# A change to a kernel

A Trainium2 kernel in raw Bass. Each change is traced through the code before it is run; then its result is given, and at the end why.

## The inputs

From the reference program:

~~~python
D_MODEL = 2048
BATCH = 1
SEQ = 256
DEPTH = 1
EPS = 1e-6
D_MIX = D_MODEL
RET_HEADS = 8
RET_DV = D_MIX // (2 * RET_HEADS)
RET_DK = RET_DV // 2
RET_CHUNK = 128
RET_W = RET_HEADS * RET_DV
NSA_HEADS = 8
NSA_GROUPS = 2
NSA_HPG = NSA_HEADS // NSA_GROUPS
NSA_DH = D_MIX // (2 * NSA_HEADS)
NSA_W = NSA_HEADS * NSA_DH
KV_W = NSA_GROUPS * NSA_DH
CMP_LEN = 32
CMP_STRIDE = 16
CMP_HIDDEN = 2 * NSA_DH
SEL_BLOCK = 64
SEL_TOPK = 16
SEL_QCHUNK = 32
WINDOW = 512
WIN_QBLOCK = 128
N_BUCKETS = 32
MAX_DISTANCE = 128
PEER_HEADS = 8
PEER_NKEYS = 128
PEER_N = PEER_NKEYS * PEER_NKEYS
PEER_DQ = 256
PEER_TOPK = 16
PEER_TOKCHUNK = 128
SPLITS = (RET_HEADS * RET_DK, RET_HEADS * RET_DK, RET_W, RET_W, NSA_W, 6 * KV_W, 3 * NSA_HEADS)
IN_COLS = 2 * RET_HEADS * RET_DK + 2 * RET_W + NSA_W + 6 * KV_W + 3 * NSA_HEADS
kernel_name = 'hybrid_retnet_nsa_peer'
_drawn_inputs = setup_inputs
def setup_inputs(seed: int = 0) -> dict:
    key = jax.random.key(seed)
    ks = jax.random.split(key, 16)
    nrm = jax.random.normal
    f32 = jnp.float32
    return {
        'x': nrm(ks[0], (BATCH, SEQ, D_MODEL), f32),
        'norm1_g': 1.0 + 0.02 * nrm(ks[1], (DEPTH, D_MODEL), f32),
        'w_in': nrm(ks[2], (DEPTH, D_MODEL, IN_COLS), f32) * D_MODEL ** -0.5,
        'rel_bias': 0.5 * nrm(ks[3], (N_BUCKETS, NSA_HEADS), f32),
        'ret_gn_g': 1.0 + 0.02 * nrm(ks[4], (DEPTH, RET_W), f32),
        'cmp_pe': 0.2 * nrm(ks[5], (DEPTH, 2, CMP_LEN, NSA_DH), f32),
        'cmp_w1': nrm(ks[6], (DEPTH, 2, CMP_LEN * NSA_DH, CMP_HIDDEN), f32) * (CMP_LEN * NSA_DH) ** -0.5,
        'cmp_w2': nrm(ks[7], (DEPTH, 2, CMP_HIDDEN, NSA_DH), f32) * CMP_HIDDEN ** -0.5,
        'nsa_out_g': 1.0 + 0.02 * nrm(ks[8], (DEPTH, NSA_W), f32),
        'w_out': nrm(ks[9], (DEPTH, D_MIX, D_MODEL), f32) * D_MIX ** -0.5,
        'norm2_g': 1.0 + 0.02 * nrm(ks[10], (DEPTH, D_MODEL), f32),
        'peer_wq': nrm(ks[11], (DEPTH, D_MODEL, PEER_HEADS * PEER_DQ), f32) * D_MODEL ** -0.5,
        'peer_subkeys': nrm(ks[12], (DEPTH, 2, PEER_NKEYS, PEER_DQ // 2), f32) * (PEER_DQ // 2) ** -0.5,
        'peer_u': nrm(ks[13], (DEPTH, PEER_N, D_MODEL), f32) * D_MODEL ** -0.5,
        'peer_v': 0.5 * nrm(ks[14], (DEPTH, PEER_N, D_MODEL), f32),
        'norm_f_g': 1.0 + 0.02 * nrm(ks[15], (D_MODEL,), f32),
    }
def setup_inputs(seed=0):
    import zlib
    import numpy as np
    out = dict(_drawn_inputs(seed))
    spreads = {}
    factors = {}
    for name, (base, spread) in spreads.items():
        noise = np.random.default_rng([zlib.crc32(name.encode()), seed]).standard_normal(out[name].shape)
        drawn = base * np.exp(spread * noise) if base else spread * noise
        out[name] = __import__('jax').numpy.asarray(drawn.astype(out[name].dtype))
    for name, factor in factors.items():
        out[name] = (out[name] * factor).astype(out[name].dtype)
    return out
~~~

## The kernel

This version passes the check below. Parts that the changes do not touch are left out, as marked.

~~~python
import math
from contextlib import ExitStack
import concourse.bass as bass
import numpy as np
from concourse import mybir
F32 = mybir.dt.float32
F32R = mybir.dt.float32r
U32 = mybir.dt.uint32
ALU = mybir.AluOpType
ACT = mybir.ActivationFunctionType
AX = mybir.AxisListType
P = 128
T = 256
D = 2048
KT = D // P
EPS = 1e-6
RET_HEADS, RET_DK = 8, 64
# ... lines 18 to 22 left out
N_BUCKETS, MAX_DISTANCE = 32, 128
# ... lines 24 to 29 left out
RAW = 4
PAIRS = 8
M_OUT1, M_OUT2, M_WQ, M_PEER = 44, 52, 60, 76
HALF = NKEYS // 2
# ... lines 34 to 36 left out
SPLIT_0 = m_v(0)
SPREAD_AT = 24
REST_COLS = 192
TD = 192
# ... lines 41 to 43 left out
GROUP = 4
ROUTED = 32
GATE_BLOCKS, BATCHES = HALF - ROUTED, TD // 8
GATED_EARLY = ROUTED
# ... lines 48 to 88 left out
WINDOWS_W = (PER_GROUP - 1) * CMP_STRIDE + P
def window_at(w): return 256 - CMP_STRIDE * (w - 8) - (CMP_LEN - 1)
def last_window(g): return min(PER_GROUP * g + PER_GROUP, WINDOWS) - 1
def constants():
# ... lines 93 to 97 left out
    half = RET_DK // 2
# ... lines 99 to 119 left out
    for g in range(4):
        part = far[0:N_BUCKETS, window_at(last_window(g)):][:, 0:WINDOWS_W]
        windows[N_BUCKETS * g:N_BUCKETS * (g + 1), 0:part.shape[1]] = part
    return base, mid, decay, onehots, windows
MID_W = 3 * NSA_HEADS + 2 * T + NSA_HEADS + 2 * CPAD
def build(nc, a, out):
    with ExitStack() as ctx:
        def sb(name, shape, dt=F32):
            return ctx.enter_context(nc.sbuf_tensor(name, shape, dt))
        def sem(name):
            return ctx.enter_context(nc.semaphore(name))
        bank = [ctx.enter_context(nc.psum_tensor(f"bank{b}", [P, 512], F32)) for b in range(8)]
        def at(name, words, shape, dt=F32):
            return nc.alloc_sbuf_tensor_at(name, shape, dt, offset=SBUF_0 + 4 * words)
        raw = at("raw", 0, [P, RAW, D])
        hi = at("hi", 8192, [P, 2, D], F32R)
        lo = at("lo", 12288, [P, 2, D], F32R)
# ... lines 137 to 145 left out
        xr = at("xr", 22528, [P, KT, 2 * TD], F32R)
        gs = at("gs", 45056, [P, 2, 2048])
        wm = at("wm", 49152, [P, 2, 2 * TD], F32R)
# ... lines 149 to 159 left out
        xn_last = at("xn_last", 52712, [P, 2, TD])
# ... lines 161 to 230 left out
        hidden = arena[:, 0:HALF * TD]
        rows_dram = nc.dram_tensor("bias_rows", (NSA_HEADS, P, BIAS_W), F32, kind="Internal").ap()
        res_dram = nc.dram_tensor("residual", (P, 4096), F32, kind="Internal").ap()
        gate_dram = nc.dram_tensor("gate_matrix", (STORED_GROUPS, P, TD, GROUP_J), F32, kind="Internal").ap()
        raw_loaded = [sem(f"raw_loaded{s}") for s in range(RAW)]
        hi_ready, lo_ready, block_done, cmp_done, acc_evacuated = (
            sem(s) for s in ("hi_ready", "lo_ready", "block_done", "cmp_done", "acc_evacuated"))
        x_loaded = [sem(f"x_loaded{x}") for x in range(4)]
        bias_in_loaded, windows_loaded, gains_loaded, base_loaded, wg_loaded, mid_loaded, decay_loaded, xres_loaded = (
            sem(s) for s in ("bias_in_loaded", "windows_loaded", "gains_loaded", "base_loaded", "wg_loaded", "mid_loaded", "decay_loaded", "xres_loaded"))
        consts_ready, act_hi_ready, act_lo_ready, sq_ready, ss_ready, log_ready, rstd_ready, xn_ready, sq_summed, sq_step, unscaled = (
            sem(s) for s in ("consts_ready", "act_hi_ready", "act_lo_ready", "sq_ready", "ss_ready", "log_ready", "rstd_ready", "xn_ready",
                             "sq_summed", "sq_step", "unscaled"))
        rows_ready, rows_copied, rows_stored, bias_loaded, cbias_ready, cbias_copied = (
            sem(s) for s in ("rows_ready", "rows_copied", "rows_stored", "bias_loaded", "cbias_ready", "cbias_copied"))
        wg_hi_ready, wg_lo_ready, gate_acc, gate_scaled, gate_turned, gate_exp, gate_step, gate_ready = (
            sem(s) for s in ("wg_hi_ready", "wg_lo_ready", "gate_acc", "gate_scaled", "gate_turned", "gate_exp", "gate_step", "gate_ready"))
        blk_ready, parts_copied, hid_turned, hid_ready, kc_acc, kc_copied, zeroed, wide_ready, vc_acc, vch_ready, v_turned, v_copied = (
            sem(s) for s in ("blk_ready", "parts_copied", "hid_turned", "hid_ready", "kc_acc", "kc_copied", "zeroed", "wide_ready", "vc_acc", "vch_ready",
                             "v_turned", "v_copied"))
        cs_acc, cstep, cexp, pc_ready, pcT_acc, pcT_copied = (
            sem(s) for s in ("cs_acc", "cstep", "cexp", "pc_ready", "pcT_acc", "pcT_copied"))
        s_acc, s_biased, s_max, s_nmax, p_exp, p_rec, p_coef, p_ready, pT_acc, pT_copied, pv_done, o_copied = (
            sem(s) for s in ("s_acc", "s_biased", "s_max", "s_nmax", "p_exp", "p_rec", "p_coef", "p_ready", "pT_acc",
                             "pT_copied", "pv_done", "o_copied"))
        halves_swapped, rot_sin, rot_cos, rotated, rv_turned, rv_copied, rv_summed, rv_centred = (
            sem(s) for s in ("halves_swapped", "rot_sin", "rot_cos", "rotated", "rv_turned", "rv_copied", "rv_summed", "rv_centred"))
        osq_ready, oss_acc, olog, orstd, mixed = (sem(s) for s in ("osq_ready", "oss_acc", "olog", "orstd", "mixed"))
        r_acc, r_decayed, y_acc, y_copied, ysq_ready, yss_acc, ylog, yrstd, silu_ready, ynorm = (
            sem(s) for s in ("r_acc", "r_decayed", "y_acc", "y_copied", "ysq_ready", "yss_acc", "ylog",
                             "yrstd", "silu_ready", "ynorm"))
        res_stored, q_scores, q_copied, route, route_exp, choices_ready, ch_turned, ch_copied = (
            sem(s) for s in ("res_stored", "q_scores", "q_copied", "route", "route_exp", "choices_ready", "ch_turned", "ch_copied"))
        exp_due, sparse_spread, acc_begun, xs_ready, picked_ready, pairs_loaded = (
            sem(s) for s in ("exp_due", "sparse_spread", "acc_begun", "xs_ready", "picked_ready", "pairs_loaded"))
# ... lines 266 to 274 stand in the diff
            sem(s) for s in ("onehots_ready", "gate_rows", "gate_evac", "res_loaded"))
        gate_stored = [sem(f"gate_stored{s}") for s in range(2)]
        gate_loaded = [sem(f"gate_loaded{s}") for s in range(2)]
        gated, wm_hi, wm_lo, half_kept, sums_done, fin_sq, fin_sum, fin_log, fin_rstd, fin_ready, gf_loaded, out_stored = (
            sem(s) for s in ("gated", "wm_hi", "wm_lo", "half_kept", "sums_done", "fin_sq", "fin_sum", "fin_log", "fin_rstd",
                             "fin_ready", "gf_loaded", "out_stored"))
# ... lines 281 to 287 left out
        def _(sp):
            def load(src, n):
                sp.dma_start(raw[:, n % RAW, :], src).then_inc(raw_loaded[n % RAW], 16)
            def load_after(src, m, s):
                sp.wait_ge(hi_ready, m + 1)
                sp.wait_ge(lo_ready, m + 1)
                sp.dma_start(raw[:, s, :], src).then_inc(raw_loaded[s], 16)
# ... lines 295 to 314 left out
            with sp.Fori(1, 4) as lap:
                for r in range(2):
                    load_after(a["w_in"][2 * lap + (PAIRS + r)], 2 * lap + (PAIRS - 2 + r), 2 * r)
                    sp.wait_ge(cmp_done, 2 * lap + (r - 1))
                    sp.dma_start(raw[:, 2 * r + 1, :], a["cmp_w1"][2 * lap + r]).then_inc(raw_loaded[2 * r + 1], 16)
            for s in range(RAW):
                if s % 2:
                    sp.wait_ge(cmp_done, 7 + s // 2)
                    sp.dma_start(raw[:, s, :], a["w_in"][16 + s]).then_inc(raw_loaded[s], 16)
                else:
                    load_after(a["w_in"][16 + s], 14 + s // 2, s)
            with sp.Fori(5, W_IN_TILES // RAW) as lap:
                for s in range(RAW):
                    load_after(a["w_in"][RAW * lap + s], RAW * lap + (s - RAW), s)
# ... lines 329 to 333 left out
            with sp.Fori(1, KT // RAW) as lap:
                for s in range(RAW):
                    load_after(a["w_out"][RAW * lap + s], RAW * lap + (M_OUT1 - RAW + s), s)
            with sp.Fori(0, KT // RAW) as lap:
                for s in range(RAW):
                    load_after(a["wq"][RAW * lap + s], RAW * lap + (M_WQ - RAW + s), s)
            def load_after_block(src, done, s):
                sp.wait_ge(block_done, done)
                sp.dma_start(raw[:, s, :], src).then_inc(raw_loaded[s], 16)
            def load_after_v(src, done, s):
                sp.wait_ge(v_lo_ready, done)
                sp.dma_start(raw[:, s, :], src).then_inc(raw_loaded[s], 16)
            for half in range(2):
# ... lines 347 to 353 stand in the diff
                    with sp.Fori(1, HALF // RAW) as lap:
                        for s in range(RAW):
                            load_after_block(a["u"][RAW * lap + s], RAW * lap + (m_u(0) - RAW + s + 1), s)
                def load_v(mv, s):
# ... lines 358 to 364 stand in the diff
                first = 0 if half == 0 else HALF // GROUP_J - GATED_EARLY // GROUP_J
                for q in range(early):
                    for r in range(GROUP_J):
                        load_v(GROUP_J * q + r, r % RAW)
                        if half == 0 and q == 0 and r == 3:
                            sp.wait_ge(gate_rows, BATCHES)
                            sp.wait_ge(res_stored, 16)
                            sp.dma_start(res_back[:, :], res_dram).then_inc(res_loaded, 16)
                    if q == 1:
                        for s in range(2):
                            sp.wait_ge(gate_stored[s], 16 * (TD // 32))
# ... lines 376 to 384 left out
            sp.wait_ge(block_done, m_v(1) + 8)
# ... lines 386 to 400 left out
        def _(pool):
# ... lines 402 to 404 left out
            pool.wait_ge(block_done, PAIRS)
            for part in range(2):
                first = P * (1 - part)
                skew = bass.AP(tensor=rows_dram.tensor, offset=P - 1 + first,
                               ap=[[BIAS_W - 1, P], [P * BIAS_W, NSA_HEADS], [1, P * (part + 1)]])
                pool.dma_start(bias[:, :, P * part:P * part + P * (part + 1)], skew).then_inc(bias_loaded, 16)
            pool.wait_ge(acc_evacuated, RK + 4)
# ... lines 412 to 415 left out
            pool.wait_ge(acc_evacuated, M_WQ)
            pool.dma_start(res_dram, res).then_inc(res_stored, 16)
            pool.wait_ge(picked_ready, 1)
            for part in range(2):
                pool.dma_start(pairs[TS * part:TS * (part + 1), :, :],
                               picked[TS:P, :, PAIR_TILES * part:PAIR_TILES * (part + 1)]).then_inc(pairs_loaded, 16)
# ... lines 422 to 436 left out
            for b in range(PAIRS_LISTED, 4 * HALF):
# ... lines 438 to 445 left out
                if ahead:
                    pool.wait_ge(block_done, M_PEER + b - 1 - GATHER_LEAD)
# ... lines 448 to 452 left out
        def _(pe):
# ... lines 454 to 458 left out
            def weights_block(m, s, others=0, act_count=0, grain=4, x=act, beside=None):
                pe.wait_ge(hi_ready, m + 1)
                pe.wait_ge(lo_ready, m + 1)
                if not (isinstance(m, int) and m < 2):
                    pe.wait_ge(acc_evacuated, m - (others + 1))
                for k in range(KT):
# ... lines 465 to 467 left out
                    w = slice(k * P, (k + 1) * P)
                    last = product(bank[s % 2][:, 0:T], hi[:, s % 2, w], lo[:, s % 2, w], x[:, k, 0:T], x[:, k, T:2 * T],
                                   k == 0, k == KT - 1)
                    if k == KT - 1:
                        last.then_inc(block_done, 1)
                    if beside:
                        beside(k)
            def w_out_block(m, s, k0, act_count=0):
                pe.wait_ge(hi_ready, m + 1)
                pe.wait_ge(lo_ready, m + 1)
                pe.wait_ge(acc_evacuated, m - 1)
                for f in range(2):
                    for k in range(8):
# ... lines 481 to 483 left out
                        w = slice((8 * f + k) * P, (8 * f + k + 1) * P)
                        last = product(bank[s % 2][:, f * T:(f + 1) * T], hi[:, s % 2, w], lo[:, s % 2, w],
                                       act[:, k0 + k, 0:T], act[:, k0 + k, T:2 * T], k == 0, k == 7)
                last.then_inc(block_done, 1)
            rows = N_BUCKETS + 1
            pe.wait_ge(windows_loaded, 32)
            for x in range(PER_GROUP):
                for g in range(4):
                    w = PER_GROUP * g + x
                    if w < WINDOWS:
                        z, part = window_at(w) - window_at(last_window(g)), slice(N_BUCKETS * g, N_BUCKETS * (g + 1))
                        last = mm(bank[3 + g][:, x * 8:x * 8 + 8], windows[part, z:z + P], rb_groups[part, :], start=True, stop=True)
# ... lines 496 to 509 left out
            for k in range(KT):
                mm(bank[7][0:48, T:2 * T], wg_r[:, k, 0:48], act[:, k, 0:T], start=(k == 0), stop=False, skip_group_check=True)
                last = mm(bank[7][0:24, T:2 * T], wg_r[:, k, 0:24], act[:, k, T:2 * T], start=False, stop=(k == KT - 1),
                          skip_group_check=True)
# ... lines 514 to 524 left out
            for j in range(8):
# ... lines 526 to 528 left out
                for l in range(8):
                    at, x = (CMP_LEN * kind + 8 * q + l) * 30, 32 * (l % 4)
                    last = mm(bank[7][x:x + 30, 2 * P * kind:2 * P * (kind + 1)], blk_flat[:, at:at + 30],
                              raw[:, slot, l * 2 * P:(l + 1) * 2 * P], start=(q == 0 and l < 4), stop=(q == 3 and l >= 4),
                              skip_group_check=True)
# ... lines 534 to 593 left out
            def r_scores(h):
                part = slice(RET_DK * (h % 2), RET_DK * (h % 2 + 1))
                q, k, dst = tile(RQ + h // 2)[part, :], tile(RK + h // 2)[part, :], bank[2 + h % 2]
# ... lines 597 to 672 left out
            weights_block(M_WQ, 0, act_count=KT + 6, grain=2, x=h_parts)
# ... lines 674 to 680 left out
            for s in range(1, RAW):
                weights_block(M_WQ + s, s, x=h_parts)
            with pe.Fori(1, KT // RAW) as lap:
                for s in range(RAW):
                    weights_block(RAW * lap + (M_WQ + s), s, x=h_parts)
            def u_block(r, s):
                pe.wait_ge(raw_loaded[s], (r - s) * (16 // RAW) + 16 * ((m_u(0) + 8) // RAW + 1))
                pe.wait_ge(acc_evacuated, r + (M_PEER - 1))
                for k in range(KT):
                    last = mm(bank[s % 2][:, 0:TD], raw[:, s, k * P:(k + 1) * P], xn[:, k, 0:TD], start=(k == 0), stop=(k == KT - 1))
                last.then_inc(block_done, 1)
            def u_split_block(r, s, opening=False):
                if opening:
                    pe.wait_ge(half_kept, r + 1)
                    pe.wait_ge(xr_lo, KT)
# ... lines 696 to 711 stand in the diff
                u_block(r, r)
                if r == 0:
                    pe.wait_ge(decay_loaded, 32)
                    pe.wait_ge(acc_evacuated, M_PEER)
                    for x in range(8):
                        tt, g0 = 1 - x // 4, 4 * (x % 4)
# ... lines 718 to 723 left out
                if r == 1:
                    pe.wait_ge(acc_begun, 4)
                    for c in range(4):
                        for j in range(4):
                            k = 4 * c + j
                            for part in range(2):
                                last = mm(bank[4 + c][TS * part:TS * (part + 1), j * P:(j + 1) * P], xn[:, k, TD:T], ident,
                                          start=True, stop=True)
                    last.then_inc(sparse_spread, 1)
                if r == 0:
                    pe.wait_ge(q_copied, 6)
                    for c in range(4):
                        if c == 2:
                            pe.wait_ge(q_copied, 8)
                        for j in range(4):
                            k = 4 * c + j
                            for part in range(2):
                                last = mm(bank[(4, 5, 2, 3)[c]][TS * part:TS * (part + 1), j * P:(j + 1) * P],
                                          res[:, k * T + TD:(k + 1) * T], ident, start=True, stop=True)
                        last.then_inc(sparse_spread, 1)
            with pe.Fori(1, ROUTED // RAW) as lap:
                for s in range(RAW):
                    u_block(RAW * lap + s, s)
# ... lines 747 to 764 left out
            for half in range(2):
                if half:
                    for r in range(RAW):
                        u_split_block(r, r, opening=(r < 2))
                    with pe.Fori(1, HALF // RAW) as lap:
                        for s in range(RAW):
                            u_split_block(RAW * lap + s, s)
                else:
                    pe.wait_ge(gate_evac, BATCHES)
                    pe.wait_ge(gate_applied, BATCHES)
                def v_block(mv, s, opening=False, closing=False):
                    pe.wait_ge(wm_hi, mv + (HALF * half + 1))
# ... lines 777 to 821 stand in the diff
                        if dc % 2 == 0:
                            pe.wait_ge(fold_even, dc // 2 + 1)
                            pe.wait_ge(fold_odd, dc // 2 + 1)
                        last = mm(bank[4 + dc // 2][TS * (dc % 2):TS * (dc % 2 + 1), :], fold_rows, fold_in[:, dc * 512:(dc + 1) * 512],
                                  start=True, stop=True)
                    last.then_inc(folded, 1)
                for s in range(RAW):
                    v_block(s, s, opening=(s == 0))
                if half == 0:
                    pe.wait_ge(res_loaded, 16)
                    for dc in range(4):
                        for j in range(4):
                            k = 4 * dc + j
                            mm(bank[dc][:, j * P:(j + 1) * P], res_back[:, k * T:k * T + P],
                               ident, start=False, stop=False, skip_group_check=True)
                    for dc in range(4):
                        for j in range(4):
                            k, x = 4 * dc + j, j % 2
                            last = mm(bank[4 + dc][TS * x:TS * (x + 1), j * P:(j + 1) * P], res_back[:, k * T + P:k * T + TD],
                                      ident, start=False, stop=False, skip_group_check=True)
                    last.then_inc(res_added, 1)
                with pe.Fori(1, HALF // RAW - 1) as lap:
                    for s in range(RAW):
                        v_block(RAW * lap + s, s)
                for s in range(RAW):
                    v_block(HALF - RAW + s, s, closing=(s == RAW - 1))
# ... lines 848 to 852 left out
        def _(ac):
            do = nc.scalar.activation
            def round_block(m, s, raw_slot, laps):
                ac.wait_ge(raw_loaded[raw_slot], 16 * laps)
                if not (isinstance(m, int) and m < 2):
                    ac.wait_ge(block_done, m - 1)
                do(hi[:, s % 2, :], raw[:, raw_slot, :], ACT.Copy).then_inc(hi_ready, 1)
# ... lines 860 to 862 left out
            def round_lap(m, lap, s, base_lap):
                ac.wait_ge(raw_loaded[s], 16 * lap + 16 * base_lap)
                ac.wait_ge(block_done, m - 1)
                do(hi[:, s % 2, :], raw[:, s, :], ACT.Copy).then_inc(hi_ready, 1)
# ... lines 867 to 879 left out
            for k in range(KT):
                if k % 4 == 0:
                    ac.wait_ge(x_loaded[k // 4], 16)
                do(act[:, k, 0:T], hT[:, k * T:(k + 1) * T], ACT.Copy, scale=g1[:, k:k + 1]).then_inc(act_hi_ready, 1)
            for m in range(1, PAIRS):
# ... lines 885 to 887 left out
                if m == 2:
# ... lines 889 to 891 left out
                    do(head_rows, bank[2][0:NSA_HEADS, 0:BIAS_W], ACT.Copy).then_inc(rows_copied, 1)
                    ac.wait_ge(wg_loaded, 16)
                    do(wg_r[:, :, 0:24], wg, ACT.Copy).then_inc(wg_hi_ready, 1)
# ... lines 895 to 902 left out
            with ac.Fori(0, 4) as lap:
                for r in range(2):
                    ac.wait_ge(raw_loaded[2 * r], 16 * lap + 16 * (PAIRS // RAW + 1))
                    ac.wait_ge(block_done, 2 * lap + (PAIRS + r - 1))
                    do(hi[:, r, :], raw[:, 2 * r, :], ACT.Copy).then_inc(hi_ready, 1)
# ... lines 908 to 911 left out
            for x in range(0, P, 32):
                do(hid_parts[x:x + 30, :], bank[7][x:x + 30, :], ACT.Copy).then_inc(parts_copied, 1)
# ... lines 914 to 917 left out
            do(kc[:, 0:30], bank[4][:, 0:30], ACT.Copy).then_inc(kc_copied, 1)
            ac.wait_ge(cbias_copied, 7)
            for tt in range(2):
                ac.wait_ge(v_turned, tt + 1)
                do(v_tok[:, tt, :], bank[2 + tt][:, :], ACT.Copy).then_inc(v_copied, 1)
# ... lines 923 to 930 left out
            def copy_pT(u):
# ... lines 932 to 934 left out
                do(ptw[:, u % 2, :], bank[4 + u % 2][:, 0:3 * P], ACT.Copy).then_inc(pT_copied, 1)
            def copy_o(h):
                ac.wait_ge(pv_done, 2 * h + 2)
                do(tile(NQ + h), bank[6 + h % 2][:, 0:T], ACT.Copy).then_inc(o_copied, 1)
            for m in range(UNIT0, M_OUT2):
                round_static(m)
                if m == M_OUT1:
                    ac.wait_ge(mixed, 8)
                    ac.wait_ge(block_done, W_IN_TILES)
                    for k in range(0, 8, 2):
                        do(act[:, 8 + k:10 + k, 0:T], tile(NQ + k, 2).rearrange("p (k t) -> p k t", k=2), ACT.Copy).then_inc(act_hi_ready, 1)
# ... lines 946 to 949 left out
                if m == UNIT0 + 1:
                    ac.wait_ge(pcT_acc, 1)
                    do(pcT, bank[7][:, 0:T], ACT.Copy).then_inc(pcT_copied, 1)
# ... lines 953 to 962 left out
                if m in (TURN_V + 1, TURN_V + 2):
                    ac.wait_ge(rot_sin, 4)
                    for half in range(2):
                        tt = m - TURN_V - 1
                        ac.wait_ge(rv_turned, 2 * tt + half + 1)
                        do(rv_tok[:, tt, half * 512:(half + 1) * 512], bank[4 + half][:, :], ACT.Copy).then_inc(rv_copied, 1)
# ... lines 969 to 976 left out
                if 0 <= i < 4:
                    for h in (2 * i, 2 * i + 1):
                        ac.wait_ge(y_acc, h + 1)
                        do(tile(RV + h), bank[4 + h % 2][:, 0:T], ACT.Copy).then_inc(y_copied, 1)
# ... lines 981 to 983 left out
                if i == 1:
                    ac.wait_ge(acc_evacuated, W_IN_TILES)
# ... lines 986 to 994 left out
                if i == 7:
                    ac.wait_ge(ynorm, 16)
                    do(act[:, 0:8, 0:T], tile(RV, 8).rearrange("p (k t) -> p k t", k=8), ACT.Copy).then_inc(act_hi_ready, 1)
            nc.scalar.preload_act_table_set("natural_log_exp_and_others")
            def round_h(c):
                for k in (2 * c, 2 * c + 1):
                    last = do(h_parts[:, k, 0:T], res[:, k * T:(k + 1) * T], ACT.Copy, scale=g2[:, k:k + 1])
# ... lines 1002 to 1004 left out
            for c in range(8):
                round_static(M_OUT2 + c)
                if c:
                    ac.wait_ge(acc_evacuated, M_OUT2 + c)
                    round_h(c - 1)
                    square_h(c - 1)
            round_static(M_WQ)
            ac.wait_ge(acc_evacuated, M_WQ)
            round_h(7)
            round_static(M_WQ + 1)
# ... lines 1015 to 1017 left out
            for s in range(2, RAW):
                round_static(M_WQ + s)
            with ac.Fori(1, KT // RAW) as lap:
                for s in range(RAW):
                    round_lap(RAW * lap + (M_WQ + s), lap, s, (M_WQ + 8) // RAW + 1)
            def hidden_block(r):
                ac.wait_ge(block_done, m_u(0) + r + 1)
                do(hidden[:, r * TD:(r + 1) * TD], bank[r % 2][:, 0:TD], ACT.Gelu_apprx_tanh).then_inc(acc_evacuated, 1)
            def hidden_gelu(r):
                ac.wait_ge(u_summed, r + 1)
                cols = hidden[:, r * TD:(r + 1) * TD]
                do(cols, cols, ACT.Gelu_apprx_tanh).then_inc(acc_evacuated, 1)
            def pair_gelus(b):
                for q in gelus_at(b):
                    ac.wait_ge(dots_ready, GROUP * (q + 1))
                    cols = hcol[:, GROUP * q:GROUP * (q + 1)]
                    do(cols, cols, ACT.Gelu_apprx_tanh).then_inc(hcol_ready, 1)
            for x in range(8):
                ac.wait_ge(q_scores, x + 1)
                do(sc[:, 1 - x // 4, 4 * (x % 4):4 * (x % 4) + 4, :].rearrange("p g k -> p (g k)"),
                   bank[2 + x % 6][:, :], ACT.Copy).then_inc(q_copied, 1)
            for c in range(4):
                ac.wait_ge(sparse_spread, c + 1)
                do(acc[:, c * 512:(c + 1) * 512], bank[(4, 5, 2, 3)[c]][:, :], ACT.Copy, scale=0.5).then_inc(acc_begun, 1)
            ac.wait_ge(res_stored, 16)
            hidden_block(0)
            ac.wait_ge(sparse_spread, 5)
            for c in range(4):
                do(xs[:, c * 512:(c + 1) * 512], bank[4 + c][:, :], ACT.Copy).then_inc(xs_ready, 1)
# ... lines 1047 to 1059 stand in the diff
                    ac.wait_ge(wm_lo, SPREAD_AT - 1)
                if k >= 5:
                    ac.wait_ge(xr_lo, min(k, math.ceil(1.5 * k - 6.5)))
                src = xn_last[:, k - KT + 2, :] if k >= KT - 2 else xn[:, k, 0:TD]
                do(xr[:, k, 0:TD], src, ACT.Copy).then_inc(xr_hi, 1)
            def gate_copy(b):
# ... lines 1066 to 1068 left out
                for x in range(2):
                    dst = gs[:, b // 2 % 2, 0:STORED_GROUPS * 16 * GROUP_J].rearrange("p (g t j) -> p t g j", g=STORED_GROUPS, t=16)
                    t0 = 8 * (b % 2) + 4 * x
                    late = bank[4 + 2 * (b % 2) + x][:, :].rearrange("p (t n) -> p t n", t=4)[:, :, GATED_EARLY:NKEYS]
                    last = do(dst[:, t0:t0 + 4, :, :], late.rearrange("p t (g j) -> p t g j", j=GROUP_J), ACT.Copy)
                last.then_inc(gate_evac, 1)
            def round_gated(half, mv):
                weights = hidden[:, mv * TD:(mv + 1) * TD]
# ... lines 1077 to 1082 stand in the diff
                    round_split(0)
                    ac.wait_ge(gate_applied, BATCHES)
                    round_gated(0, 0)
                hidden_block(r)
                pair_gelus(r)
                if r == EXP_SPARSE or r == EXP_DENSE:
# ... lines 1089 to 1091 left out
                if r == ROUTED:
                    ac.wait_ge(ch_turned, 1)
                    for part in range(3):
                        do(choiceT[:, part, :], bank[2 + part // 2][:, (part % 2) * T:(part % 2 + 1) * T], ACT.Copy).then_inc(ch_copied, 1)
                if ROUTED + 2 <= r < ROUTED + 2 + BATCHES:
                    gate_copy(r - ROUTED - 2)
            for half in range(2):
# ... lines 1099 to 1116 left out
                        do(squares[0:TS, 0:D], fin_third, ACT.Square, accum_out=small[0:TS, 8:9]).then_inc(fin_sq, 1)
                        ac.wait_ge(fin_sq, 1)
                        rsqrt(small[0:TS, 8:9], small[0:TS, 9:10], D, fin_log, fin_rstd, 1, rows=TS)
                if half == 0:
                    round_split(HALF)
                    for x in range(2):
# ... lines 1123 to 1129 stand in the diff
            for dc in (0, 2):
                ac.wait_ge(sums_done, dc + 2)
                do(fold_in[:, dc * 512:(dc + 1) * 512], bank[4 + dc][:, :], ACT.Copy).then_inc(fold_even, 1)
            for dc in range(2):
                ac.wait_ge(fin_added, dc + 1)
                square(fin_first[:, dc * 512:(dc + 1) * 512], dc)
            ac.wait_ge(sums_done, 8)
            square(bank[2][:, :], 2)
            ac.wait_ge(block_done, m_v(1) + HALF)
# ... lines 1139 to 1147 left out
        def _(dv):
            vec = nc.vector
            def rest_block(m, s, raw_slot):
                dv.wait_ge(hi_ready, m + 1)
                vec.tensor_tensor(lo[:, s % 2, :], raw[:, raw_slot, :], hi[:, s % 2, :].bitcast(F32), ALU.subtract).then_inc(lo_ready, 1)
            def rest_static(m):
                rest_block(m, m, raw_at(m) % RAW)
            def rest_act(hi_count, k0, k1, src):
                dv.wait_ge(act_hi_ready, hi_count)
                vec.tensor_tensor(act[:, k0:k1, T:2 * T], src, act[:, k0:k1, 0:T].bitcast(F32), ALU.subtract).then_inc(act_lo_ready, 1)
            def scaled(m, s, dst):
                dv.wait_ge(block_done, m + 1)
                vec.tensor_tensor(dst, bank[s % 2][:, 0:T], rstd[:, :], ALU.mult).then_inc(acc_evacuated, 1)
# ... lines 1161 to 1164 left out
            for k in range(KT):
# ... lines 1166 to 1168 left out
                vec.scalar_tensor_tensor(out=act[:, k, T:2 * T], in0=hT[:, k * T:(k + 1) * T], scalar=g1[:, k:k + 1],
                                         in1=act[:, k, 0:T].bitcast(F32), op0=ALU.mult, op1=ALU.subtract).then_inc(act_lo_ready, 1)
            def unscaled_block(m):
                dv.wait_ge(block_done, m + 1)
                vec.tensor_copy(tile(m), bank[m % 2][:, 0:T]).then_inc(acc_evacuated, 1)
            for m in range(1, PAIRS):
# ... lines 1175 to 1183 left out
                if m == 4:
                    dv.wait_ge(rstd_ready, 1)
                    scaled(2, 2, tile(2))
                    dv.wait_ge(acc_evacuated, 2)
# ... lines 1188 to 1194 left out
                if m == 3:
                    dv.wait_ge(wg_loaded, 16)
                    dv.wait_ge(wg_hi_ready, 1)
                    vec.tensor_tensor(wg_r[:, :, 24:48], wg, wg_r[:, :, 0:24].bitcast(F32), ALU.subtract).then_inc(wg_lo_ready, 1)
# ... lines 1199 to 1211 left out
                if m == 7:
# ... lines 1213 to 1216 left out
                    for tt in range(2):
                        for g in range(4):
                            w0, w1 = max(PER_GROUP * g, 8 * (1 - tt)), min(last_window(g) + 1, 8 * (1 - tt) + NCMP)
                            if w0 < w1:
                                seen_at = slice(w0 - 8 * (1 - tt), w1 - 8 * (1 - tt))
# ... lines 1222 to 1225 left out
                    for kind in range(2):
                        for g in range(GROUPS):
                            dv.wait_ge(acc_evacuated, (KC, VC)[kind] + g + 1)
                            rows_of = tile((KC, VC)[kind] + g).rearrange("p (c l) -> p l c", l=CMP_STRIDE)
                            for lh in range(2):
                                ls = slice(16 * lh, 16 * lh + 16)
# ... lines 1232 to 1234 left out
            with dv.Fori(0, 4) as lap:
                for r in range(2):
                    rest_block(2 * lap + (PAIRS + r), r, 2 * r)
                    scaled(2 * lap + (PAIRS + r - 1), r - 1, proj[:, bass.ds(2 * T * lap + (PAIRS + r - 1) * T, T)])
# ... lines 1239 to 1319 left out
            def add_residual(m, s, where):
                dv.wait_ge(block_done, m + 1)
                vec.tensor_tensor(where, bank[s % 2][:, :], where, ALU.add).then_inc(acc_evacuated, 1)
# ... lines 1323 to 1383 left out
            def rest_h(c):
                dv.wait_ge(act_hi_ready, KT + 6 + c)
                for k in (2 * c, 2 * c + 1):
                    last = vec.scalar_tensor_tensor(out=h_parts[:, k, T:2 * T], in0=res[:, k * T:(k + 1) * T], scalar=g2[:, k:k + 1],
                                                    in1=h_parts[:, k, 0:T].bitcast(F32), op0=ALU.mult, op1=ALU.subtract)
# ... lines 1389 to 1409 left out
            for s in range(1, RAW):
                rest_static(M_WQ + s)
                if s == 1:
                    dv.wait_ge(rstd_ready, 2)
                scaled(M_WQ + s - 1, s - 1, qT[:, (s - 1) * T:s * T])
                normalise((0, 5, 10)[s - 1], (5, 10, KT)[s - 1])
            with dv.Fori(1, KT // RAW) as lap:
                for s in range(RAW):
                    rest_block(RAW * lap + (M_WQ + s), s, s)
                    scaled(RAW * lap + (M_WQ + s - 1), s - 1, qT[:, bass.ds(RAW * T * lap + (s - 1) * T, T)])
            scaled(M_PEER - 1, 1, qT[:, (KT - 1) * T:KT * T])
# ... lines 1421 to 1426 left out
            def pair_item():
# ... lines 1428 to 1433 left out
                if kind == "v" and j % GROUP == 0:
                    q = j // GROUP
                    dv.wait_ge(hcol_ready, q + 1)
                    cols = slice(GROUP * q, GROUP * (q + 1))
                    vec.tensor_tensor(wcol[:, cols], hcol[:, cols], pair_gates[:, cols], ALU.mult).then_inc(wcol_ready, 1)
# ... lines 1439 to 1469 left out
            def route_tokens(tt, items):
# ... lines 1471 to 1492 left out
                vec.tensor_tensor(gates, cs[:, tt], cs[:, tt, :, 0:1].to_broadcast([P, PH, PK]), ALU.subtract).then_inc(exp_due, 1)
                cols = slice(tt * P, (tt + 1) * P)
                step(vec.tensor_scalar(cab_u[:, 0, cols], ci[:, cols], 4, None, ALU.logical_shift_right))
                step(vec.tensor_scalar(cab_u[:, 1, cols], ci[:, cols], 15, None, ALU.bitwise_and))
                routed()
                step(vec.tensor_copy(cab[:, :, cols], cab_u[:, :, cols]))
                routed()
                for side in range(2):
                    step(vec.tensor_tensor(pick[:, tt], cab[:, side, cols].unsqueeze(2).to_broadcast([P, P, PK]),
# ... lines 1502 to 1536 left out
            def apply_gates(b):
                dv.wait_ge(gate_rows, b + 1)
                for x in range(2):
                    t0 = 8 * b + 4 * x
                    rows = bank[4 + 2 * (b % 2) + x][:, :].rearrange("p (t n) -> p n t", t=4)[:, 0:GATED_EARLY, :]
                    part = hidden[:, 0:GATED_EARLY * TD].rearrange("p (n t) -> p n t", t=TD)[:, :, t0:t0 + 4]
                    last = vec.tensor_tensor(part, rows, part, ALU.mult)
                last.then_inc(gate_applied, 1)
            dv.wait_ge(acc_evacuated, M_PEER + GATED_EARLY)
            for b in range(BATCHES):
                onehots(b)
                if b:
                    apply_gates(b - 1)
# ... lines 1550 to 1560 stand in the diff
                                  AX.X, ALU.add).then_inc(u_summed, 1)
            def spread_rest(k):
                src = xn_last[:, k - KT + 2, :] if k >= KT - 2 else xn[:, k, 0:TD]
                dv.wait_ge(xr_hi, k + 1)
                vec.tensor_tensor(xr[:, k, TD:2 * TD], src, xr[:, k, 0:TD].bitcast(F32), ALU.subtract).then_inc(xr_lo, 1)
# ... lines 1566 to 1575 stand in the diff
                    x = mv + HALF * half - GATED_EARLY
                    if x >= 0:
                        g, r = x // GROUP_J % 2, x % GROUP_J
                        if r == 0:
                            dv.wait_ge(gate_loaded[g], 16 * (x // (2 * GROUP_J) + 1))
                        if x >= 2:
                            dv.wait_ge(wm_lo, x - 1 + GATED_EARLY)
                        dv.wait_ge(acc_evacuated, M_PEER + HALF * half + min(mv + 2, HALF))
                        gated_rows = wmt[:, (mv % 2) * TD:(mv % 2 + 1) * TD]
# ... lines 1585 to 1594 stand in the diff
                    if half == 0 and 0 <= mv - SPREAD_AT - 1 < KT:
                        spread_rest(mv - SPREAD_AT - 1)
                    dv.wait_ge(wm_hi, mv + (HALF * half + 1))
                    both = wm[:, mv % 2, :]
                    vec.tensor_tensor(both[:, 2 * P:3 * P], gated_rows[:, 0:P], both[:, 0:P].bitcast(F32), ALU.subtract)
                    vec.tensor_tensor(both[:, P + TS:2 * P], gated_rows[:, P:TD], both[:, P:P + TS].bitcast(F32),
                                      ALU.subtract).then_inc(wm_lo, 1)
# ... lines 1602 to 1606 left out
            for dc in (1, 3):
                dv.wait_ge(sums_done, dc + 2)
                vec.tensor_copy(fold_in[:, dc * 512:(dc + 1) * 512], bank[4 + dc][:, :]).then_inc(fold_odd, 1)
            for dc in range(2):
                dv.wait_ge(sums_done, dc + 6)
# ... lines 1612 to 1624 left out
def kernel(x, norm1_g, w_in, rel_bias, ret_gn_g, cmp_pe, cmp_w1, cmp_w2, nsa_out_g, w_out, norm2_g, peer_wq,
# ... lines 1626 to 1633 left out
    def cols(g):
# ... lines 1635 to 1639 left out
    arrays = {
# ... lines 1641 to 1643 left out
        "gains": c(_np.concatenate([cols(norm1_g), cols(norm2_g), cols(ret_gn_g), cols(nsa_out_g)], 1)),
# ... lines 1645 to 1664 left out
~~~

## The check

Each version is built for the chip and then run in the instruction-level simulator with its race detector on. The run must end, and the outputs must be finite and agree with the reference within bounds. A version can fail by a data race, a semaphore race, a deadlock, NaN or inf, wrong values, a read of memory that it has not written, or a refusal by the build. The simulator fills memory that was never written with NaN and refuses most reads of bytes that still belong to an earlier tile. The race detector takes semaphore waits and drains, with what follows from them, as order. Queue order serves between TensorE's matmuls and transposes, except in the row-tile case below; on another engine it does not order a compute instruction's write after an earlier compute instruction's read, whatever the distance. It also counts as data races, when nothing orders them, two engines on one PSUM bank and 32-partition quadrant, reads included; two matmuls from different row tiles of one tiling mode into one bank and quadrant; and two Pool instructions in which different Q7 cores both read or both write the same 16 partitions, the cores being counted from each operand's start partition. A wait on an engine's compute instruction covers its earlier compute instructions. Most reads of SBUF or PSUM bytes last written under another tensor's name are refused, padding included.

## Change 1, to the kernel above

~~~diff
--- before.py
+++ after.py
@@ -266,9 +266,10 @@
         rows_fetched = [sem(f"rows_fetched{b}") for b in range(4)]
         dots_ready, hcol_ready, wcol_ready, acc_step, res_added, acc_folded = (
             sem(s) for s in ("dots_ready", "hcol_ready", "wcol_ready", "acc_step", "res_added", "acc_folded"))
-        v_hi_ready, v_lo_ready, v_half_done = (sem(s) for s in ("v_hi_ready", "v_lo_ready", "v_half_done"))
+        v_hi_ready, v_lo_ready, hi_used = (sem(s) for s in ("v_hi_ready", "v_lo_ready", "hi_used"))
         xr_hi, xr_lo, u_summed = (sem(s) for s in ("xr_hi", "xr_lo", "u_summed"))
         gate_applied = sem("gate_applied")
+        bank_kept = sem("bank_kept")
         fold_even, fold_odd, folded, fin_added, fin_ss = (
             sem(s) for s in ("fold_even", "fold_odd", "folded", "fin_added", "fin_ss"))
         onehots_ready, gate_rows, gate_evac, res_loaded = (
@@ -347,7 +348,7 @@
                 if half:
                     with sp.Fori(0, HALF // RAW) as lap:
                         for s in range(RAW):
-                            load_after_v(a["u"][RAW * lap + (HALF + s)], 2 * RAW * lap + 2 * (HALF - RAW + s + 1), s)
+                            load_after_v(a["u"][RAW * lap + (HALF + s)], RAW * lap + (HALF - RAW + s + 1), s)
                 else:
                     for s in range(RAW):
                         load_after(a["u"][s], M_PEER - RAW + s, s)
@@ -358,7 +359,7 @@
                     if half == 0 and mv < RAW:
                         load_after_block(a["v"][:, mv, :], m_v(0) - RAW + mv + 1, s)
                     else:
-                        load_after_v(a["v"][:, mv + HALF * half, :], 2 * (mv + 2 * HALF * half - RAW + 1), s)
+                        load_after_v(a["v"][:, mv + HALF * half, :], mv + 2 * HALF * half - RAW + 1, s)
                 def load_gates(q, g):
                     sp.dma_start(gs[:, g, 0:TD * GROUP_J], gate_dram[q].rearrange("i t j -> i (t j)")).then_inc(gate_loaded[g], 16)
                 early = GATED_EARLY // GROUP_J if half == 0 else 0
@@ -696,16 +697,16 @@
                 else:
                     pe.wait_ge(u_summed, r - 1)
                 acc_bank = bank[s % 2]
+                pe.wait_ge(v_hi_ready, r + (HALF + 1))
                 for k in range(KT):
-                    if k % 8 == 0:
-                        pe.wait_ge(v_hi_ready, 2 * r + (2 * HALF + k // 8 + 1))
-                        pe.wait_ge(v_lo_ready, 2 * r + (2 * HALF + k // 8 + 1))
                     w = slice(k * P, (k + 1) * P)
-                    mm(acc_bank[:, 0:2 * TD], hi[:, s % 2, w], xr[:, k, :], start=(k == 0), stop=False, skip_group_check=True)
+                    last = mm(acc_bank[:, 0:2 * TD], hi[:, s % 2, w], xr[:, k, :], start=(k == 0), stop=False, skip_group_check=True)
+                last.then_inc(hi_used, 1)
+                pe.wait_ge(v_lo_ready, r + (HALF + 1))
+                for k in range(KT):
+                    w = slice(k * P, (k + 1) * P)
                     last = mm(acc_bank[:, 0:REST_COLS], lo[:, s % 2, w], xr[:, k, 0:REST_COLS], start=False, stop=(k == KT - 1),
                               skip_group_check=True)
-                    if k == 7:
-                        last.then_inc(v_half_done, 1)
                 last.then_inc(block_done, 1)
             pe.wait_ge(xn_ready, KT)
             for r in range(RAW):
@@ -777,45 +778,56 @@
                     pe.wait_ge(wm_lo, mv + (HALF * half + 1))
                     w, vh, vl = wm[:, s % 2, :], hi[:, s % 2, :], lo[:, s % 2, :]
                     whole, packed, rest = w[:, 0:P], w[:, P:2 * P], w[:, 2 * P:3 * P]
-                    def split_loaded(part):
-                        pe.wait_ge(v_hi_ready, 2 * mv + (4 * HALF * half + 1 + part))
-                        pe.wait_ge(v_lo_ready, 2 * mv + (4 * HALF * half + 1 + part))
-                    def second_tile(dc):
+                    def rounded_ready():
+                        pe.wait_ge(v_hi_ready, mv + (2 * HALF * half + 1))
+                    def rest_ready():
+                        pe.wait_ge(v_lo_ready, mv + (2 * HALF * half + 1))
+                    def rounded_second(dc):
                         cols = slice(dc * 512, (dc + 1) * 512)
                         mm(bank[4 + dc][:, :], packed, vh[:, cols], start=opening and half == 0, stop=False, skip_group_check=True)
+                    def rest_second(dc):
+                        cols = slice(dc * 512, (dc + 1) * 512)
                         return mm(bank[4 + dc][0:TS, :], packed[:, 0:TS], vl[:, cols], start=False, stop=closing, skip_group_check=True)
-                    def first_tile(dc):
+                    def rounded_first(dc):
                         cols = slice(dc * 512, (dc + 1) * 512)
-                        mm(bank[dc][:, :], whole, vl[:, cols], start=opening and (half == 0 or dc < 2), stop=False, skip_group_check=True)
-                        mm(bank[dc][:, :], whole, vh[:, cols], start=False, stop=False, skip_group_check=True)
-                        return mm(bank[dc][:, :], rest, vh[:, cols], start=False, stop=closing, skip_group_check=True)
+                        mm(bank[dc][:, :], whole, vh[:, cols], start=opening and (half == 0 or dc < 2), stop=False, skip_group_check=True)
+                        return mm(bank[dc][:, :], rest, vh[:, cols], start=False, stop=False, skip_group_check=True)
+                    def rest_first(dc):
+                        cols = slice(dc * 512, (dc + 1) * 512)
+                        return mm(bank[dc][:, :], whole, vl[:, cols], start=False, stop=closing, skip_group_check=True)
+                    rounded_ready()
                     if closing and half:
+                        rest_ready()
                         for dc in range(4):
-                            if dc % 2 == 0:
-                                split_loaded(dc // 2)
-                            second_tile(dc).then_inc(sums_done, 1)
+                            rounded_second(dc)
+                            rest_second(dc).then_inc(sums_done, 1)
                         for dc in range(4):
-                            last = first_tile(dc)
+                            rounded_first(dc)
+                            last = rest_first(dc)
                             if dc < 3:
                                 last.then_inc(sums_done, 1)
                             if dc == 1:
                                 fold_second_tiles()
                     else:
-                        for part in range(2):
-                            split_loaded(part)
-                            for dc in (2 * part, 2 * part + 1):
-                                second_tile(dc)
-                            if opening and part == 0:
-                                if half:
-                                    pe.wait_ge(u_summed, HALF)
-                                else:
-                                    pe.wait_ge(acc_evacuated, M_PEER + HALF)
-                            for dc in (2 * part, 2 * part + 1):
-                                last = first_tile(dc)
-                                if closing and dc == 0:
-                                    last.then_inc(sums_done, 1)
-                            if part == 0:
-                                last.then_inc(v_half_done, 1)
+                        for dc in range(4):
+                            rounded_second(dc)
+                        if opening:
+                            if half:
+                                pe.wait_ge(u_summed, HALF)
+                            else:
+                                pe.wait_ge(acc_evacuated, M_PEER + HALF)
+                        for dc in range(4):
+                            last = rounded_first(dc)
+                        last.then_inc(hi_used, 1)
+                        rest_ready()
+                        for dc in range(4):
+                            rest_second(dc)
+                        for dc in range(4):
+                            last = rest_first(dc)
+                            if closing and dc == 0:
+                                last.then_inc(sums_done, 1)
+                            if closing and dc == 1:
+                                last.then_inc(bank_kept, 1)
                     last.then_inc(block_done, 1)
                 def fold_second_tiles():
                     for dc in range(4):
@@ -1047,13 +1059,12 @@
             def round_split(n):
                 s, m = n % RAW, SPLIT_0 + n
                 ac.wait_ge(raw_loaded[s], 16 * ((m + 8) // RAW + 1))
-                for part in range(2):
-                    if part == 0 and n >= 2:
-                        ac.wait_ge(v_half_done, n - 1)
-                    else:
-                        ac.wait_ge(block_done, m - 1)
-                    cols = slice(part * 1024, (part + 1) * 1024)
-                    do(hi[:, s % 2, cols], raw[:, s, cols], ACT.Copy).then_inc(v_hi_ready, 1)
+                if n >= 2:
+                    ac.wait_ge(hi_used, n - 1)
+                    ac.wait_ge(v_lo_ready, n - 1)
+                else:
+                    ac.wait_ge(block_done, M_WQ + KT)
+                do(hi[:, s % 2, :], raw[:, s, :], ACT.Copy).then_inc(v_hi_ready, 1)
             def spread_xn(k):
                 if k == 0:
                     ac.wait_ge(res_added, 1)
@@ -1077,6 +1088,8 @@
                 if half or mv >= GATED_EARLY:
                     ac.wait_ge(gated, mv + (HALF * half + 1) - GATED_EARLY)
                     weights = wmt[:, (mv % 2) * TD:(mv % 2 + 1) * TD]
+                if half or mv >= 2:
+                    ac.wait_ge(block_done, SPLIT_0 + 2 * HALF * half + mv - 1)
                 do(wm[:, mv % 2, 0:TD], weights, ACT.Copy).then_inc(wm_hi, 1)
             for r in range(1, HALF):
                 if r == HALF - 1:
@@ -1123,7 +1136,7 @@
                         if x == 0:
                             ac.wait_ge(sums_done, 1)
                         else:
-                            ac.wait_ge(v_half_done, HALF)
+                            ac.wait_ge(bank_kept, 1)
                         do(kept[x], bank[x][:, :], ACT.Copy).then_inc(half_kept, 1)
             def square(src, x):
                 do(squares[:, x * 512:(x + 1) * 512], src, ACT.Square, accum_out=small[:, x:x + 1]).then_inc(fin_sq, 1)
@@ -1550,11 +1563,11 @@
                 items_to(items_by(ROUTED + b - 1))
             apply_gates(BATCHES - 1)
             items_to(items_by(HALF - 1))
-            def rest_split(n, part):
-                cols = slice(part * 1024, (part + 1) * 1024)
-                dv.wait_ge(v_hi_ready, 2 * n + part + 1)
-                vec.tensor_tensor(lo[:, n % 2, cols], raw[:, n % RAW, cols], hi[:, n % 2, cols].bitcast(F32),
-                                  ALU.subtract).then_inc(v_lo_ready, 1)
+            def rest_split(n):
+                dv.wait_ge(v_hi_ready, n + 1)
+                if n >= 2:
+                    dv.wait_ge(block_done, SPLIT_0 + n - 1)
+                vec.tensor_tensor(lo[:, n % 2, :], raw[:, n % RAW, :], hi[:, n % 2, :].bitcast(F32), ALU.subtract).then_inc(v_lo_ready, 1)
             def sum_u(r):
                 dv.wait_ge(block_done, m_u(1) + r + 1)
                 vec.tensor_reduce(hidden[:, r * TD:(r + 1) * TD], bank[r % 2][:, 0:2 * TD].rearrange("p (a t) -> p t a", a=2),
@@ -1566,10 +1579,9 @@
             for half in range(2):
                 if half:
                     for r in range(HALF):
-                        rest_split(HALF + r, 0)
                         if r >= 2:
                             sum_u(r - 2)
-                        rest_split(HALF + r, 1)
+                        rest_split(HALF + r)
                         items_to(items_by(2 * HALF + r - 1))
                 for mv in range(HALF):
                     gated_rows = hidden[:, mv * TD:(mv + 1) * TD]
@@ -1585,10 +1597,9 @@
                         vec.tensor_tensor(gated_rows, hidden[:, mv * TD:(mv + 1) * TD],
                                           gs[:, g, 0:TD * GROUP_J].rearrange("p (t j) -> p t j", j=GROUP_J)[:, :, r],
                                           ALU.mult).then_inc(gated, 1)
-                    rest_split(2 * HALF * half + mv, 0)
                     if half and mv < 2:
                         sum_u(HALF - 2 + mv)
-                    rest_split(2 * HALF * half + mv, 1)
+                    rest_split(2 * HALF * half + mv)
                     if half == 0 and mv == SPREAD_AT - 2:
                         for k in range(2):
                             vec.tensor_copy(xn_last[:, k, :], xn[:, KT - 2 + k, 0:TD])
~~~

### Trace

1. The hunks in diff order.
 - Names: `v_half_done` becomes `hi_used`; `bank_kept` is added.
 - SP: u and v load waits move from two `v_lo_ready` counts per tile to one.
 - PE `u_split_block`: all `hi` products, `hi_used`, then all `lo` products.
 - PE `v_block`: the same split over banks 0 to 7, with `bank_kept` at the close of half 0.
 - ACT `round_split`: one copy of 2048 columns with new waits.
 - ACT `round_gated`: a new `block_done` wait before `wm` is written.
 - ACT keep of bank 1: now waits on `bank_kept`.
 - DVE `rest_split`: one subtraction with a `block_done` wait; its calls merge in pairs.

2. Numbering. HALF is 64 and KT is 16. The passing waits give blocks 76..139 for u half 0, v half 0 from `SPLIT_0` = 140, u half 1 from 204 and v half 1 from 268. Split tile n runs 0..191 and belongs to block 140+n. Its slots are `n % 2` in `hi`/`lo` and `n % 4` in `raw`. The definitions of `m_u` and `m_v` are left out, but `load_after_block(... m_v(0) - RAW + mv + 1)` and `hidden_block` agree with this.

3. Is a `raw` slot reloaded too early? v half 0, mv=4 waits `v_lo_ready` 4-4+1 = 1, so tile 0 is subtracted. u, lap 0, s=0 waits 64-4+1 = 61, which is tile 60 of slot 0. u, lap 15, s=3 waits 60+64 = 124, tile 123, and tile 127 follows. v half 1, mv=0 waits 128-4+1 = 125, tile 124. `rest_split` waits `v_hi_ready` n+1 first, so ACT's read of the slot is covered too. PE no longer touches `raw` here. Each count names the previous holder.

4. Can `hi` be overwritten while it is read? `if n >= 2:` waits `hi_used` n-1 and `v_lo_ready` n-1. Increments of `hi_used` are one per block: v half 0 gives 64 (its closing block takes the `else` branch), u gives 65..128, and v half 1 gives 129..191, its last block giving none. The largest wait is n=191 for 190, so no starvation. At n=2 the wait for 1 means block 0 has issued and completed `rounded_second` and `rounded_first`, the latter holding both `whole` and `rest` against `vh`. After the increment only `vl` is read. In `u_split_block` the `hi` loop ends before the increment in the same way. DVE's read of tile n-2 is `v_lo_ready` n-1. Both readers are named by a direct wait.

5. The first two tiles wait only `block_done` 76 instead of 139 or 140. Are old readers missed? u half 0 reads `raw`, so the last `hi`/`lo` readers among PE blocks are 74 and 75, and 76 covers both. Those blocks waited `lo_ready`, so DVE's reads of `hi` are covered as well. For an alias unseen in the layout, `round_split(0)` is issued at r=63 after `hidden_block(62)`, which already waited `block_done` 139. The call of `round_split(1)` is left out; if it follows the loop, `hidden_block(63)` has waited 140.

6. `lo`: `rest_split(n)` waits `block_done` 140+n-1, which completes block 140+n-2, the last reader of that slot. n=2 waits 141, block 140. n=66 waits 205, block 204. n=191 waits 330, block 329. For n=0 and 1, `v_hi_ready` carries ACT's wait of 76. PE waits `v_lo_ready` n+1 before any `lo` read: `r + (HALF+1)` is 65 for u tile 0, and `mv + 2*HALF*half + 1` is 129 for v half 1. Correct at both ends.

7. `wm`: earlier its release rested on `round_split` waiting for the full block. That now releases earlier, so could ACT overwrite `wm[:, mv%2]` while rest products read it? The added line waits `block_done` 140+128*half+mv-1. Half 0, mv=2 gives 141, block 140 done. mv=63 gives 202, block 201. Half 1, mv=0 gives 267 and mv=1 gives 268, far past half 0's v blocks. DVE's own `wm` write follows `wm_hi` mv+1, which follows that wait. This closes it.

8. Deadlock in half 0. PE block 140 needs `wm_hi` 1, `wm_lo` 1, `v_hi_ready` 1, then `acc_evacuated` 140 and `v_lo_ready` 1. DVE at mv=0 does tile 0 without a block wait, then the `wm` rest. ACT does `round_split(0)`, `round_gated(0,0)`, `hidden_block(63)`. At mv=2 DVE waits 141, whose block needs only mv=0 products. ACT's `round_split(2)` needs `hi_used` 1, which PE posts before its `rest_ready`. No cycle: every party waits only on block mv-2.

9. Deadlock in u and into half 1. DVE at r: `sum_u(r-2)` waits `block_done` 204+r-1, and `rest_split(64+r)` waits the same number. PE block r waits `u_summed` r-1, supplied by that `sum_u`, then its tile. For half 1 mv=0, DVE `sum_u(62)` and `rest_split(128)` both need 267. PE block 268 then does `rounded_second` and waits `u_summed` 64. That comes at DVE mv=1, from `sum_u(63)`, which needs 268 completed blocks; block 267 (u tile 63) is already done. `rest_split(129)` also needs 268, not block 268 itself. `rest_split(130)` needs 269 and comes after `sum_u(63)`. The ACT order in left-out lines matters, among other things for whether `round_gated(1,0)` precedes earlier u rounds, which nothing printed suggests; the old `round_split(128)` waited 267 as well.

10. Banks and accumulation flags. Half 0 opening: `rounded_second` starts banks 4..7 after `gate_evac` and `gate_applied`; `rounded_first` starts banks 0..3 after `acc_evacuated` 140. The start now sits on `whole` by `vh`, the first matmul in each bank, and `rest_first` has start=False. In half 1 only dc<2 start, after `u_summed` 64; banks 2..7 keep their sums. For u, k=0 of the `hi` loop starts 384 columns and `lo` adds into 0:192, all of them written. The same three products per tile are summed, so only rounding order changes. The PSUM page of the Trainium skill says a start clears bits over the whole bank and its quadrants; each bank has one opening group here.

11. Bank sharing at the end of half 0. Does ACT copy bank 0 or 1 while PE writes it? `sums_done` 1 sits on `rest_first(0)`, the last write of bank 0, and `bank_kept` on `rest_first(1)`. PE then writes banks 2 and 3. The first u blocks wait `half_kept` r+1. `bank_kept` is incremented once, because the half 1 closing branch omits it.

12. Final closing: four second tiles give `sums_done` 2..5, first tiles give 6, 7, 8, matching the waits `dc + 2`, `dc + 6` and 8. `fold_second_tiles` still sits after dc=1. `rest_ready` precedes all `vl` reads. The older order had waited only part 0 before bank 4, so users of `sums_done` 2 now follow more, not less.

13. Legality. New matmuls keep 512-column outputs in one bank; DVE subtracts SBUF operands; semaphore counters have one engine each. Replacing one name and adding one leaves the visible semaphore tally near 155.

14. Weighing. No certain fault emerges. The riskiest new access is ACT's write of `wm` now that `hi` is released early, closed by `ac.wait_ge(block_done, SPLIT_0 + 2 * HALF * half + mv - 1)`; next is the `hi` overwrite, closed by `hi_used` with `v_lo_ready`. The remaining doubt lies in left-out ACT and SP lines. The forecast is that the version passes.

Verdict before the run: it passes the check (chance of passing: 88 in 100).

### Result

The version passed the check. It also gave the right result on a Trainium2 chip.

## Why change 1 passed

A near version failed with a data race:

~~~text
RaceCondition: Single-core race (core 0)
WRITE(hi_50) without proper synchronization with prior op READ(hi_50) which is DVE instruction #1298, but this WRITE is only synchronized with DVE instructions through #1297.
Prior Instruction I-11753 : DVE TensorTensor wait:S[block_done]>=203 out=[dt.float32r@lo_51_set:[[4096, 128], [1, 2048]]] in=[dt.float32@raw_49_set:[[8192, 128], [1, 2048]], dt.float32@hi_50_set:[[4096, 128], [1, 2048]]] op=AluOpType.subtract  update:S[v_lo_ready]++1
[cut]
~~~

From that version to this one:

~~~diff
--- before.py
+++ after.py
@@ -1062,4 +1062,5 @@
                 if n >= 2:
                     ac.wait_ge(hi_used, n - 1)
+                    ac.wait_ge(v_lo_ready, n - 1)
                 else:
                     ac.wait_ge(block_done, M_WQ + KT)
~~~

The easiest break is ACT overwriting `hi` while DVE still reads it. The rule, from the check, is that a compute instruction's write needs a wait or an explicit drain, or what follows from them, covering each earlier reader. `hi` has two readers, PE and DVE, and `hi_used` names only PE.

`round_split(n)` therefore waits both `ac.wait_ge(hi_used, n - 1)` and `ac.wait_ge(v_lo_ready, n - 1)`. The near version lacks the second line. Its message names DVE `TensorTensor wait:S[block_done]>=203`. Since `SPLIT_0 + n - 1` = 140 + 64 - 1, this is `rest_split(64)`, the first u tile of half 1, in slot 0. The unnamed write is likely ACT's copy in `round_split(66)`, whose `hi_used` wait is 65.

In `u_split_block`, `hi_used` follows products that need `v_hi_ready` 65. `v_lo_ready` is waited only afterwards, so `hi_used` says nothing about DVE's subtraction.

The v blocks of half 0 likely escaped because `v_block` waits `wm_lo` mv+1 first. DVE issues that increment after `rest_split(mv)`, and a wait on an engine's compute instruction covers its earlier compute instructions. Before the change, `v_half_done` followed a `v_lo_ready` wait in both block kinds, so it carried DVE's read.

With the line restored, the wait for 65 covers tile 64. PE's later `lo` reads are protected separately by `rest_split`'s `block_done` wait.

The trace in hindsight. The forecast was right. Step 4 decided it: `hi_used` for PE and `v_lo_ready` for DVE.

- Step 8, "every party waits only on block mv-2": the opening PE block also waits `acc_evacuated` 140, and DVE waits `gate_loaded`.
- Step 10, "each bank has one opening group here": banks 0 and 1 are started by v half 0, by u split blocks and again by v half 1. Their waits separate these.
- Step 13, "semaphore counters have one engine each": `acc_evacuated` is incremented by DVE and ACT; the changed counters do have one engine each.

Steps 5 and 9 leaned on left-out ACT order. The pass settles that doubt and the deadlock questions for this build, and the chip gave the right result.

To carry over. When a "buffer used" signal is moved ahead of the consumer's wait on a second reader, check that the next overwrite waits on that reader directly, and test each kind of block separately, since another wait may cover it in one kind and not in the other.
